# A change to a kernel

A Trainium2 kernel in raw Bass. Each change is traced through the code before it is run; then its result is given, and at the end why.

## The inputs

From the reference program:

~~~python
D_MODEL = 1024
BATCH = 1
SEQ = 512
DEPTH = 2
DEC_BATCH = 8
DEC_SEQ = 4
PAST_LEN = 256
PAGE_SIZE = 128
N_MIXERS = 2
N_ATTN_LAYERS = (DEPTH + 1) // 2
N_SSD_LAYERS = DEPTH // 2
DILATED_GROUPS = ((128, 1), (512, 4), (2048, 16))
ATTN_Q_HEADS = 16
ATTN_KV_HEADS = 4
HEAD_DIM = 128
ATTN_WIDTH = ATTN_Q_HEADS * HEAD_DIM
ATTN_KV_WIDTH = ATTN_KV_HEADS * HEAD_DIM
ATTN_SPLITS = [ATTN_WIDTH] * 3 + [ATTN_KV_WIDTH] * 3 + [ATTN_KV_WIDTH] * 3 + [ATTN_WIDTH]
ATTN_IN_DIM = sum(ATTN_SPLITS)
ROPE_THETA = 10000.0
SSD_D_INNER = 2 * D_MODEL
SSD_HEAD_DIM = 64
SSD_HEADS = SSD_D_INNER // SSD_HEAD_DIM
SSD_GROUPS = 4
SSD_HEADS_PER_GROUP = SSD_HEADS // SSD_GROUPS
SSD_STATE = 128
SSD_CONV = 4
SSD_CHUNK = 128
SSD_CONV_DIM = SSD_D_INNER + 2 * SSD_GROUPS * SSD_STATE
SSD_SPLITS = [SSD_D_INNER, SSD_CONV_DIM, SSD_HEADS]
SSD_IN_DIM = sum(SSD_SPLITS)
NORM_EPS = 1e-6
kernel_name = "hybrid_dilated_swa_mamba2_decoder_step"
_drawn_inputs = setup_inputs
def setup_inputs(seed: int = 0) -> dict:
    key = jax.random.key(seed)
    ks = jax.random.split(key, 20)
    f32 = jnp.float32
    def nrm(k, shape, scale):
        return scale * jax.random.normal(k, shape, f32)
    def kv_shape(win, batch, past):
        return (N_ATTN_LAYERS, batch, min(win, past), 2, ATTN_KV_HEADS, HEAD_DIM)
    dt0 = jnp.exp(jax.random.uniform(ks[15], (N_SSD_LAYERS, SSD_HEADS), f32,
                                     math.log(1e-3), math.log(1e-1)))
    return {
        "x_prompt": nrm(ks[0], (BATCH, SEQ, D_MODEL), 1.0),
        "x_sample": nrm(ks[1], (DEC_BATCH, DEC_SEQ, D_MODEL), 1.0),
        "cache_kv_w128": nrm(ks[2], kv_shape(DILATED_GROUPS[0][0], DEC_BATCH, PAST_LEN), 1.0),
        "cache_kv_w512": nrm(ks[3], kv_shape(DILATED_GROUPS[1][0], DEC_BATCH, PAST_LEN), 1.0),
        "cache_kv_w2048": nrm(ks[4], kv_shape(DILATED_GROUPS[2][0], DEC_BATCH, PAST_LEN), 1.0),
        "state_ssm": nrm(ks[5], (N_SSD_LAYERS, DEC_BATCH, SSD_HEADS, SSD_HEAD_DIM, SSD_STATE), 0.1),
        "state_conv": nrm(ks[6], (N_SSD_LAYERS, DEC_BATCH, SSD_CONV - 1, SSD_CONV_DIM), 1.0),
        "norm_pre": 1.0 + nrm(ks[7], (DEPTH, D_MODEL), 0.05),
        "norm_post": 1.0 + nrm(ks[8], (DEPTH, D_MODEL), 0.05),
        "attn_w_in": nrm(ks[9], (N_ATTN_LAYERS, D_MODEL, ATTN_IN_DIM), D_MODEL ** -0.5),
        "attn_w_out": nrm(ks[10], (N_ATTN_LAYERS, ATTN_WIDTH, D_MODEL), ATTN_WIDTH ** -0.5),
        "ssd_w_in": nrm(ks[11], (N_SSD_LAYERS, D_MODEL, SSD_IN_DIM), D_MODEL ** -0.5),
        "ssd_conv_w": nrm(ks[12], (N_SSD_LAYERS, SSD_CONV, SSD_CONV_DIM), SSD_CONV ** -0.5),
        "ssd_conv_b": nrm(ks[13], (N_SSD_LAYERS, SSD_CONV_DIM), 0.02),
        "ssd_dt_bias": dt0 + jnp.log(-jnp.expm1(-dt0)),
        "ssd_a_log": jnp.log(jax.random.uniform(ks[14], (N_SSD_LAYERS, SSD_HEADS), f32, 1.0, 16.0)),
        "ssd_d": 1.0 + nrm(ks[16], (N_SSD_LAYERS, SSD_HEADS), 0.1),
        "ssd_norm_w": 1.0 + nrm(ks[17], (N_SSD_LAYERS, SSD_D_INNER), 0.05),
        "ssd_w_out": nrm(ks[18], (N_SSD_LAYERS, SSD_D_INNER, D_MODEL), SSD_D_INNER ** -0.5),
    }
def setup_inputs(seed=0):
    import zlib
    import numpy as np
    out = dict(_drawn_inputs(seed))
    spreads = {}
    factors = {}
    for name, (base, spread) in spreads.items():
        noise = np.random.default_rng([zlib.crc32(name.encode()), seed]).standard_normal(out[name].shape)
        drawn = base * np.exp(spread * noise) if base else spread * noise
        out[name] = __import__('jax').numpy.asarray(drawn.astype(out[name].dtype))
    for name, factor in factors.items():
        out[name] = (out[name] * factor).astype(out[name].dtype)
    return out
~~~

## The kernel

This version passes the check below. Parts that the changes do not touch are left out, as marked.

~~~python
from contextlib import ExitStack
import numpy as np
import concourse.bass as bass
from concourse import mybir
F32 = mybir.dt.float32
F32R = mybir.dt.float32r
ALU = mybir.AluOpType
ACT = mybir.ActivationFunctionType
AX = mybir.AxisListType.X
P = 128
D = 1024
KD = D // P
SEQ = 512
NB, NT = 8, 4
NS = NB * NT
TOK = SEQ + NS
HALF = TOK // 2
# ... lines 18 to 20 left out
HD = 128
NG = 4
# ... lines 23 to 27 left out
KI = INNER // P
EPS = 1e-6
# ... lines 30 to 33 left out
    def sb(self, name, shape, dt=F32):
        return self.ctx.enter_context(self.nc.sbuf_tensor(f"{self.tag}_{name}", shape, dt))
# ... lines 36 to 78 left out
def norm_phase(nc, tag, xt, ident, ident_dram, uhi, ulo, pre, src, ring, w_dram, w_at):
    w, whi, wlo = ring
    with ExitStack() as ctx:
        m = Mem(nc, ctx, tag)
        w_pre = m.sb("w_pre", [P, D])
        normed = m.sb("normed", [P, 2, D])
# ... lines 85 to 91 left out
        squares, mean_ready, inv_ready, rstd_ready = \
            (m.sem(n) for n in ("squares", "mean_ready", "inv_ready", "rstd_ready"))
# ... lines 94 to 172 left out
def mix_phase(nc, tag, w_out, y_dram, xt, x_src, ident, post, dst, pre=None, uhi=None, ulo=None):
    with ExitStack() as ctx:
# ... lines 175 to 184 left out
        YS = 8
# ... lines 186 to 191 left out
        normed = w[:, 0, :].rearrange("p (s d) -> p s d", s=2)
# ... lines 193 to 202 left out
        cleared, squares = m.sem("cleared"), m.sem("squares")
        weighted, weighted_last = m.sem("weighted"), m.sem("weighted_last")
        stat_step, inv_ready, rstd_ready = m.sem("stat_step"), m.sem("inv_ready"), m.sem("rstd_ready")
# ... lines 206 to 472 left out
UNITS = {0: [[(1, 0), (1, 1), (2, 1), (2, 2)], [(3, 2), (3, 3), (0, 0)]],
# ... lines 474 to 509 left out
def attention_phase(nc, uhi, ulo, ident, ring, w_in_dram, tables, caches, y_dram, p_kv, s_kv):
    w, whi, wlo = ring
    plan = ATTN
    with ExitStack() as ctx:
# ... lines 514 to 592 left out
        y_stored = m.sem("y_stored")
        caches_copied = m.sem("caches_copied")
        block = ctx.enter_context(nc.Block())
        def bank(st, item):
            return small[st.place(item)[0]]
# ... lines 598 to 693 left out
        def _(pe):
# ... lines 695 to 712 left out
            def small_item(st, g, item):
# ... lines 714 to 740 left out
                elif what in ("SC", "SN"):
# ... lines 742 to 745 left out
                    for w_ in range(NW):
                        for ni in range(4):
                            pair = (4 * s + ni) // 2
                            if what == "SC":
                                at = (0, P, 3 * P)[w_]
                                cols = (P, 2 * P, 64)[w_]
# ... lines 752 to 838 left out
        def _(act):
# ... lines 840 to 881 left out
            def stage(st):
                for t in range(TILES):
# ... lines 884 to 887 left out
                    for item, g in st.items(t):
# ... lines 889 to 939 left out
                        elif item[0] == "PT":
                            n = HEADS.index(item)
                            act.wait_ge(head_done, len(HEADS) * g + max(n - 1, 0))
                            cols = len(UNITS[item[2]][item[3]]) * P
# ... lines 944 to 955 left out
        def _(dve):
# ... lines 957 to 1072 left out
            def stage(st):
                h = st.head
                for t in range(TILES):
# ... lines 1076 to 1078 left out
                    for item, g in st.items(t):
                        if item[0] == "S":
                            mask_and_top(st, g, item)
                        elif item[0] == "KT" and item[2] % 2 == 1:
# ... lines 1083 to 1086 left out
                            dve.tensor_copy(keys_t[:, ni, :], bank(st, item)[:, 0:CW]).then_inc(keys_odd_ready, 1)
# ... lines 1088 to 1114 left out
        def _(pool):
# ... lines 1116 to 1120 left out
            def stage(st):
                g = st.head
                for t in range(TILES if g is not None else 0):
# ... lines 1124 to 1145 left out
                    pool.tensor_tensor(dst, a, b, ALU.add).then_inc(qk_ready, 1)
# ... lines 1147 to 1149 left out
                    pool.tensor_tensor(new, a, b, ALU.add).then_inc(qk_ready, 1)
            all_groups(pool, ATTN, stage)
XBC = 6
HG = 8
NHEADS = NG * HG
PD = 64
GW = HG * PD
ST = 128
TAPS = 4
PRE = TAPS - 1
WIDE = SEQ + PRE + NB * (NT + PRE)
COMP = WIDE - PRE
# ... lines 1162 to 1166 left out
def channel(t, e):
    if t == B_AT:
        return INNER + e * ST
# ... lines 1170 to 1209 stand in the diff
                     (17, ("AT",)), (18, ("AS",)), (18, ("AD",)), (18, ("BN", 0)), (18, ("BN", 1))):
        events.append((at, 1, item, 0 if item[0] != "BN" else -1))
    return [(at, item, e) for at, _, item, e in sorted(events, key=lambda v: v[:2])]
SSD_EVENTS = ssd_events()
SLOTS = SSD_EVENTS[-1][0] + 1
BANKED = ("PAR", "DT", "TD", "NW", "AC", "AT", "AS", "CB", "BT", "CS", "BS", "HT", "TB", "TX", "X", "YD", "OS", "ST", "HN", "YO",
# ... lines 1216 to 1219 left out
def ssd_phase(nc, uhi, ulo, ident, w_in_dram, tables, params, states, y_dram, p_out, s_out_dram, scratch):
# ... lines 1221 to 1223 left out
    s_ssm, s_conv = s_out_dram
    acs_p_dram, acs_s_dram, b_diag_dram = scratch
    with ExitStack() as ctx:
# ... lines 1227 to 1229 left out
        own = m.sb("own", [NS, NB])
        sel = m.sb("sel", [P, NS])
        ones = m.sb("ones", [P, P])
# ... lines 1233 to 1235 left out
        nw_col = m.sb("nw_col", [P, KI])
# ... lines 1237 to 1246 left out
        raw = m.sb("raw", [P, 2, WIDE])
        conv = m.sb("conv", [P, 2, WIDE])
        tails = m.sb("tails", [P, 2, XBC, TAIL])
        tail_rows = m.sb("tail_rows", [TAIL, XBC * P])
        xbc = m.sb("xbc", [P, 2, XBC, TOK])
# ... lines 1252 to 1259 left out
        c_own = m.sb("c_own", [P, NB * (NS + NT)])
        x_rows = m.sb("x_rows", [P, 2, GW])
        x_end = m.sb("x_end", [P, 2, GW])
        bc = m.sb("bc", [P, 2, HG, P])
        decay = m.sb("decay", [P, 2, HG, P])
        grown = m.sb("grown", [P, 2, 4, P])
        to_end = m.sb("to_end", [P, 2, HG])
        chunk_decay = m.sb("chunk_decay", [P, 2, HG])
        decay_rows = m.sb("decay_rows", [P, 4, NB])
        state = m.sb("state", [P, GW])
        state_rows = m.sb("state_rows", [P, 4 * ST])
        h0 = m.sb("h0", [P, 4, NB, ST])
        h0_t = m.sb("h0_t", [P, 4, GW])
        tmp = m.sb("tmp", [P, GW])
        own_te = tmp[0:NS, 0:HG * NB].rearrange("p (h n) -> p h n", h=HG)
        y = m.sb("y", [P, 2, 4, TOK])
        var = m.sb("var", [P, TOK])
        spare = y[:, 1].rearrange("p j t -> p (j t)")
        n_all = TT * NHEADS
        wd = spare[:, 0:KD * NHEADS].rearrange("p (k n) -> p k n", k=KD)
# ... lines 1280 to 1298 left out
        raw_ready, past_ready, tap0_ready, conv_ready, xbc_ready, tail_ready = \
            s("raw_ready"), s("past_ready"), s("tap0_ready"), s("conv_ready"), s("xbc_ready"), s("tail_ready")
        z_ready = s("z_ready")
# ... lines 1302 to 1305 left out
        seg_ready, te_ready, decay_ready, grown_ready = s("seg_ready"), s("te_ready"), s("decay_ready"), s("grown_ready")
        te_step, te_s_ready = s("te_step"), s("te_s_ready")
        weights_ready, x_rows_ready, x_end_ready = s("weights_ready"), s("x_rows_ready"), s("x_end_ready")
        x_hi_ready, x_lo_ready = s("x_hi_ready"), s("x_lo_ready")
        state_ready, diag_ready, off_ready, y_added = s("state_ready"), s("diag_ready"), s("off_ready"), s("y_added")
# ... lines 1311 to 1318 stand in the diff
            return RING.index((item, e))
        def bank(item, e):
            return small[ring(item, e) % BANKS]
# ... lines 1322 to 1349 left out
        def _(sp):
# ... lines 1351 to 1355 left out
            def load_par(e):
                for k, n in RUNS:
                    lo, hi, at = k * P, (k + n) * P, slice(channel(k, e), channel(k, e) + n * P)
                    past = state_conv[0].rearrange("n k c -> (n k) c")[:, at]
                    sp.dma_start(par_rows[0:NB * PRE, lo:hi], past).then_inc(par_in, 16)
                    sp.dma_start(par_rows[NB * PRE:NB * PRE + TAPS, lo:hi], conv_w[0][:, at]).then_inc(par_in, 16)
                    sp.dma_start(par_rows[NB * PRE + TAPS:PAR, lo:hi], conv_b[:, at]).then_inc(par_in, 16)
            def load_h0(e, j):
                src = state_ssm[0].rearrange("n h p s -> (h p) n s")[GW * e + P * j:GW * e + P * (j + 1)]
                sp.dma_start(h0[:, j], src).then_inc(h0_in, 16)
# ... lines 1366 to 1383 left out
            sp.dma_start(b_diag_dram[0:3 * NS * NB * ST].rearrange("(p c) -> p c", p=P),
                         decay[:, 0].rearrange("p h i -> p (h i)")[:, 0:3 * NS * NB * ST // P]).then_inc(diag_out, 16)
            for j in range(4):
                load_h0(0, j)
            for _, item, e in SSD_EVENTS:
# ... lines 1389 to 1397 left out
                elif what == "AD":
                    sp.wait_ge(acs_f_ready, 2)
                    sp.dma_start(acs_p_dram.rearrange("c h i -> h c i"),
                                 acs_f[:, 0:SEQ].rearrange("h (c i) -> h c i", c=LAST)).then_inc(acs_out, 16)
                    sp.dma_start(acs_s_dram, acs_f[:, SEQ:TOK]).then_inc(acs_out, 16)
                elif what == "BN":
# ... lines 1404 to 1409 left out
                    else:
                        sp.wait_ge(grown_ready, n - 1)
# ... lines 1412 to 1418 left out
                elif what == "BC":
                    n = 5 * e + item[1]
                    sp.wait_ge(grown_ready, n - 1)
                    src = acs_p_dram[CHUNKS[item[1]], HG * e:HG * (e + 1)].rearrange("h i -> (h i)")
                    sp.dma_start(bc[:, n % 2].rearrange("p h i -> p (h i)"), bcast_rows(src)).then_inc(bc_in[n % 2], 16)
                elif what == "BD":
# ... lines 1425 to 1428 left out
                    for part, src in enumerate((b_hi, b_lo, b_hi)):
# ... lines 1430 to 1432 left out
                        for t in range(NT):
                            sp.dma_start(diag[:, t, 0:ST], src[t:NS:NT, :].bitcast(F32)).then_inc(diag_out, 16)
                elif what == "BL":
                    sp.wait_ge(diag_out, 16 + 16 * 3 * NT * (e + 1))
                    sp.wait_ge(h0_new, 8 * e)
                    sp.dma_start(b_parts[:, :].bitcast(F32), b_diag_dram[0:3 * NS * NB * ST].rearrange("(r c) -> r c", r=3 * NS)) \
                        .then_inc(diag_in, 16)
                elif what == "TO":
                    sp.wait_ge(tails_ready, 2 * e + 2)
                    for k, n in RUNS:
                        lo, hi, at = k * P, (k + n) * P, slice(channel(k, e), channel(k, e) + n * P)
                        sp.dma_start(p_conv[0, 0][:, at], tail_rows[0:PRE, lo:hi]).then_inc(tails_stored, 16)
# ... lines 1445 to 1454 stand in the diff
                        load_h0(e + 1, j)
                elif what == "FD":
                    sp.wait_ge(final_ready, e + 1)
                    sp.dma_start(p_ssm[0, 0].rearrange("h p s -> (h p) s")[GW * e:GW * (e + 1)]
# ... lines 1459 to 1467 stand in the diff
        @block.tensor
        def _(pe):
            def turn(out, ins, one):
                return pe.matmul(out, ins, one, is_transpose=True, start=True, stop=True)
            def project(i, q):
                r = i % PAIR
                if q == 0:
                    pe.wait_ge(wlo_ready, i + 1)
                    if i >= PAIR:
                        if SSD_TILES[i - PAIR][0] == "C":
                            pe.wait_ge(raw_ready, conv_index(i - PAIR) + 1)
                        else:
                            pe.wait_ge(z_ready, z_index(i - PAIR) + 1)
# ... lines 1481 to 1489 left out
            def from_old(e, half):
# ... lines 1491 to 1494 left out
                pe.wait_ge(h0_t_ready, 8 * e + 4 * half + 4)
# ... lines 1496 to 1500 left out
            def banked(item, e):
# ... lines 1502 to 1539 left out
                elif what == "CB":
                    pe.wait_ge(xbc_ready, XBC * e + C_AT + 1)
# ... lines 1542 to 1557 left out
                elif what == "TB":
                    pe.wait_ge(tail_ready, XBC * e + 4)
                    for j in range(4):
                        last = turn(b[0:TAIL, j * P:(j + 1) * P], tails[:, e % 2, j, :], ident[:, :])
                elif what == "TX":
                    pe.wait_ge(tail_ready, XBC * e + XBC)
                    for j in range(2):
                        last = turn(b[0:TAIL, j * P:(j + 1) * P], tails[:, e % 2, 4 + j, :], ident[:, :])
                elif what == "X":
                    c = CHUNKS[k]
                    pe.wait_ge(xbc_ready, XBC * e + XBC)
# ... lines 1569 to 1596 left out
                elif what == "HN":
# ... lines 1598 to 1600 left out
                    j, half = k // 2, k % 2
                    last = pe.matmul(b[:, :], x_parts[:, j * P:(j + 1) * P], b_parts[:, half * 512:(half + 1) * 512],
                                     start=True, stop=True)
                elif what == "FS":
                    pe.wait_ge(state_ready, 4 * e + 4)
# ... lines 1606 to 1615 stand in the diff
                if slot < 4 * NTILES:
                    project(slot // 4, slot % 4)
# ... lines 1618 to 1625 left out
        def _(act):
# ... lines 1627 to 1631 left out
            def raw_out(i):
                n = conv_index(i)
                if n >= 2:
                    act.wait_ge(conv_ready, 3 * (n - 1))
# ... lines 1636 to 1638 left out
                act.activation(to[:, PRE + HALF:PRE + SEQ], x[:, 1, 0:SEQ - HALF], ACT.Copy)
                new = to[:, PRE + SEQ:WIDE].rearrange("p (n k) -> p n k", n=NB)[:, :, PRE:PRE + NT]
                act.activation(new, x[:, 1, SEQ - HALF:HALF].rearrange("p (n k) -> p n k", n=NB), ACT.Copy) \
                    .then_inc(raw_ready, 1)
            def first_tap(i):
# ... lines 1644 to 1650 stand in the diff
                _, e, t = SSD_TILES[i]
                n = conv_index(i)
                if t == 0 and e >= 2:
# ... lines 1654 to 1661 stand in the diff
                _, e, j = SSD_TILES[i]
                if j == 0 and e:
                    act.wait_ge(var_ready, 2 * e)
                act.activation(two(z[:, j, :]), halves(proj[:, i % PAIR]), ACT.Silu).then_inc(z_ready, 1)
            def tile(i):
                act.wait_ge(proj_ready, i + 1)
                if SSD_TILES[i][0] == "C":
                    if i == 0:
                        act.wait_ge(zeroed, 1)
                    raw_out(i)
                else:
# ... lines 1673 to 1680 stand in the diff
                act.activation(dst[0:PD], src[0:PD, 0::2], ACT.Exp)
                return act.activation(dst[PD:P], src[PD:P, 1::2], ACT.Exp)
            def sample_decay(e):
                n = 5 * e
                b = bc[:, n % 2].rearrange("p h i -> p (h i)")[:, 0:HG * NS].rearrange("p (h i) -> p h i", h=HG)
                act.wait_ge(seg_ready, n + 1)
                x = decay[0:NS, n % 2, :, 0:NS]
                act.activation(x, x, ACT.Exp).then_inc(decay_ready, 1)
                if e:
                    act.wait_ge(h0_scaled, 8 * e)
                    act.wait_ge(off_ready, 4 * e - 1)
                last_tokens = b.rearrange("p h (n t) -> p h n t", t=NT)[:, :, :, NT - 1]
                both(decay_rows[:, :, :], last_tokens)
                both(grown[:, n % 2, :, 0:NS], b).then_inc(grown_ready, 1)
            def chunk_decays(e, k):
                n, c = 5 * e + k, CHUNKS[k]
                act.wait_ge(seg_ready, n + 1)
                if n >= 2:
                    act.wait_ge(x_end_ready, n - 1)
                act.activation(to_end[:, n % 2, :], decay[:, n % 2, :, P - 1], ACT.Exp).then_inc(te_ready, 1)
                act.wait_ge(te_ready, 4 * e + k)
                x = decay[:, n % 2].rearrange("p h i -> p (h i)")
                act.activation(x, x, ACT.Exp).then_inc(decay_ready, 1)
                if c == 0:
                    act.sem_inc(grown_ready, 1)
                    return
                act.wait_ge(state_ready, 4 * e + k - 2)
                act.wait_ge(off_ready, 4 * e + {2: 1, 3: 0, 4: 2}[k])
                act.activation(chunk_decay[:, n % 2, :], bc[:, n % 2, :, P - 1], ACT.Exp)
                both(grown[:, n % 2], bc[:, n % 2]).then_inc(grown_ready, 1)
            for i in range(PAIR):
                w_high(i)
# ... lines 1713 to 1715 left out
            for _, item, e in SSD_EVENTS:
                what = item[0]
# ... lines 1718 to 1723 stand in the diff
                        act.wait_ge(conv_ready, 3 * XBC * (e - 1))
                    act.activation(par[:, e % 2].rearrange("p t k -> p (t k)"), bank(item, e)[:, 0:XBC * PAR], ACT.Copy) \
# ... lines 1726 to 1733 left out
                elif what == "NW":
                    filled(act, item, e)
                    act.activation(nw_col[:, :], bank(item, e)[:, 0:KI], ACT.Copy).then_inc(nw_ready, 1)
# ... lines 1737 to 1743 left out
                elif what == "AT":
                    filled(act, item, e)
                    act.activation(acs_f[:, 0:SEQ], bank(item, e)[0:NHEADS, :], ACT.Copy).then_inc(acs_f_ready, 1)
                elif what == "AS":
                    filled(act, item, e)
                    act.activation(acs_f[:, SEQ:TOK], bank(item, e)[0:NHEADS, 0:NS], ACT.Copy).then_inc(acs_f_ready, 1)
# ... lines 1750 to 1755 left out
                elif what == "BS":
                    filled(act, item, e)
                    if e:
                        act.wait_ge(diag_out, 16 + 16 * 3 * NT * e)
                    act.activation(b_hi[:, :], bank(item, e)[0:NS, 0:ST], ACT.Copy).then_inc(b_hi_ready, 1)
                elif what == "HT":
# ... lines 1762 to 1766 left out
                    act.activation(h0_t[:, k % 4, :], bank(item, e)[:, :], ACT.Copy).then_inc(h0_t_ready, 1)
# ... lines 1768 to 1771 left out
                elif what == "TB":
# ... lines 1773 to 1775 left out
                    act.activation(tail_rows[:, 0:4 * P], bank(item, e)[0:TAIL, :], ACT.Copy).then_inc(tails_ready, 1)
                elif what == "TX":
                    filled(act, item, e)
                    act.activation(tail_rows[:, 4 * P:], bank(item, e)[0:TAIL, 0:2 * P], ACT.Copy).then_inc(tails_ready, 1)
                elif what == "X":
# ... lines 1781 to 1785 left out
                    act.activation(x_rows[0:r, n % 2, :], bank(item, e)[0:r, :], ACT.Copy).then_inc(x_rows_ready, 1)
                elif what == "XP":
                    act.wait_ge(x_end_ready, 5 * e + 1)
                    if e:
                        act.wait_ge(h0_new, 8 * e)
# ... lines 1791 to 1798 left out
                elif what == "FS":
                    filled(act, item, e)
# ... lines 1801 to 1811 stand in the diff
            def then(ins):
                nonlocal steps
# ... lines 1814 to 1843 left out
            def tap(i, k):
                _, e, t = SSD_TILES[i]
                n = conv_index(i)
                if k == 1:
# ... lines 1848 to 1856 stand in the diff
            dve.wait_ge(setup_act, 1)
            then(dve.tensor_tensor(wdlo[:, :, :], wd, wdhi[:, :, :].bitcast(F32), ALU.subtract))
            then(dve.memset(sp_a, 0.0))
            for _, item, e in SSD_EVENTS:
# ... lines 1861 to 1872 left out
                elif what == "CB":
# ... lines 1874 to 1877 left out
                    dve.tensor_tensor(cb[:, :, :], bank(item, e)[:, :].rearrange("p (c i) -> p c i", c=LAST),
                                      tri[:, :].unsqueeze(1).broadcast_to([P, LAST, P]), ALU.mult).then_inc(cb_ready, 1)
                elif what == "CS":
                    filled(dve, item, e)
                    dve.tensor_tensor(cb_s[:, :], bank(item, e)[0:NS, 0:NS], tri_s[:, :], ALU.mult).then_inc(cs_ready, 1)
                elif what == "CM":
                    dve.wait_ge(xbc_ready, XBC * e + C_AT + 1)
                    if e:
                        dve.wait_ge(off_done, 2 * e)
                    dve.tensor_copy(c_own[:, :].rearrange("p (n x) -> p n x", n=NB)[:, :, 0:NT],
                                    xbc[:, e % 2, C_AT, SEQ:TOK].rearrange("p (n t) -> p n t", n=NB)).then_inc(cm_ready, 1)
# ... lines 1889 to 1892 left out
                elif what == "SG":
# ... lines 1894 to 1902 left out
                    for h in range(HG):
# ... lines 1904 to 1908 left out
                        last = dve.tensor_scalar(decay[0:r, n % 2, h, 0:r], b, acs[0:r, c, at:at + 1],
                                                 dt_log[0:r, c, at:at + 1], ALU.subtract, ALU.min)
                    last.then_inc(seg_ready, 1)
                elif what == "TE":
                    n = 5 * e
                    dve.wait_ge(decay_ready, n + 1)
                    if e:
                        dve.wait_ge(y_added, 4 * e)
                    dve.tensor_tensor(own_te, decay[0:NS, n % 2, :, NT - 1:NS:NT], own[:, :].unsqueeze(1).broadcast_to([NS, HG, NB]),
                                      ALU.mult).then_inc(te_step, 1)
                    dve.wait_ge(te_step, e + 1)
                    if n >= 2:
                        dve.wait_ge(x_end_ready, n - 1)
                    dve.tensor_reduce(to_end[0:NS, n % 2, :], own_te, AX, ALU.add).then_inc(te_s_ready, 1)
                elif what == "WT":
                    n, c = 5 * e + k, CHUNKS[k]
                    dve.wait_ge(decay_ready, n + 1)
                    if k == 0:
                        dve.wait_ge(cs_ready, e + 1)
                        x = decay[0:NS, n % 2, :, 0:NS]
                        dve.tensor_tensor(x, x, cb_s[:, :].unsqueeze(1).broadcast_to([NS, HG, NS]), ALU.mult) \
# ... lines 1930 to 1939 left out
                elif what == "YD":
                    n, c = 5 * e + k, CHUNKS[k]
# ... lines 1942 to 1948 stand in the diff
                        last = dve.scalar_tensor_tensor(out=y[:, e % 2, j, span[c]], in0=xbc[:, e % 2, X_AT + j, span[c]],
                                                        scalar=d_col[:, at:at + 1], in1=bank(item, e)[:, j * r:(j + 1) * r],
                                                        op0=ALU.mult, op1=ALU.add)
                    last.then_inc(diag_ready, 1)
                elif what in ("OS", "YO"):
                    n = 5 * e + (0 if what == "OS" else k)
                    cols = 4 * (NS if what == "OS" else P)
                    filled(dve, item, e)
                    dve.wait_ge(grown_ready, n + 1)
                    u = 4 * e + (0 if what == "OS" else k - 1)
                    if u:
                        dve.wait_ge(y_added, u)
                    if what == "OS":
                        dve.wait_ge(te_s_ready, e + 1)
                        by = grown[:, n % 2, :, 0:NS]
                        dve.tensor_tensor(tmp[:, 0:cols].rearrange("p (j t) -> p j t", j=4),
                                          bank(item, e)[:, 0:cols].rearrange("p (j t) -> p j t", j=4), by, ALU.mult) \
                            .then_inc(off_ready, 1)
                    else:
                        by = grown[:, n % 2].rearrange("p j i -> p (j i)")
                        dve.tensor_tensor(tmp[:, :], bank(item, e)[:, :], by, ALU.mult).then_inc(off_ready, 1)
                elif what == "ST":
                    n, c = 5 * e + k, CHUNKS[k]
                    filled(dve, item, e)
                    if c == 0:
                        if e:
                            dve.wait_ge(final_ready, e)
                        dve.tensor_copy(state[:, :], bank(item, e)[:, :]).then_inc(state_ready, 1)
                    else:
                        dve.wait_ge(grown_ready, n + 1)
# ... lines 1979 to 1985 left out
                elif what == "HN":
                    j, half = k // 2, k % 2
                    filled(dve, item, e)
                    dve.wait_ge(h0_scaled, 8 * e + k + 1)
# ... lines 1990 to 2014 stand in the diff
            def w_low(i):
# ... lines 2016 to 2018 left out
            def past(i):
# ... lines 2020 to 2025 left out
                runs = raw[:, n % 2, PRE + SEQ:WIDE].rearrange("p (n k) -> p n k", n=NB)
                pool.tensor_copy(runs[:, :, 0:PRE], par[:, e % 2, t, 0:NB * PRE].rearrange("p (n k) -> p n k", n=NB)) \
                    .then_inc(past_ready, 1)
            def keep_tail(i):
# ... lines 2030 to 2035 left out
                runs = x[:, PRE + SEQ:WIDE].rearrange("p (n k) -> p n k", n=NB)
# ... lines 2037 to 2041 left out
            for _, item, e in SSD_EVENTS:
# ... lines 2043 to 2051 left out
                elif what == "XE":
                    n, r = 5 * e + k, ROWS[CHUNKS[k]]
                    pool.wait_ge(x_rows_ready, n + 1)
                    if k == 0:
                        pool.wait_ge(te_s_ready, e + 1)
# ... lines 2057 to 2069 left out
                elif what == "YA":
                    u, c = 4 * e + max(k - 1, 0), CHUNKS[k]
                    pool.wait_ge(off_ready, u + 1)
                    pool.wait_ge(diag_ready, 5 * e + k + 1)
# ... lines 2074 to 2080 stand in the diff
                        pool.wait_ge(h0_t_ready, 8 * e + 8)
# ... lines 2082 to 2087 stand in the diff
    ssd_params = (x["ssd_conv_w"], x["ssd_conv_b"], x["ssd_dt_bias"][0], x["ssd_a_log"][0], x["ssd_d"][0], x["ssd_norm_w"])
    source = (x["x_prompt"][0], x["x_sample"].rearrange("n t d -> (n t) d"))
# ... lines 2090 to 2113 left out
def tables():
    half = HD // 2
# ... lines 2116 to 2121 left out
    def ones(ok):
# ... lines 2123 to 2173 left out
~~~

## The check

Each version is built for the chip and then run in the instruction-level simulator with its race detector on. The run must end, and the outputs must be finite and agree with the reference within bounds. A version can fail by a data race, a semaphore race, a deadlock, NaN or inf, wrong values, a read of memory that it has not written, or a refusal by the build. The simulator fills memory that was never written with NaN and refuses most reads of bytes that still belong to an earlier tile. The race detector takes semaphore waits and drains, with what follows from them, as order. Queue order serves between TensorE's matmuls and transposes, except in the row-tile case below; on another engine it does not order a compute instruction's write after an earlier compute instruction's read, whatever the distance. It also counts as data races, when nothing orders them, two engines on one PSUM bank and 32-partition quadrant, reads included; two matmuls from different row tiles of one tiling mode into one bank and quadrant; and two Pool instructions in which different Q7 cores both read or both write the same 16 partitions, the cores being counted from each operand's start partition. A wait on an engine's compute instruction covers its earlier compute instructions. Most reads of SBUF or PSUM bytes last written under another tensor's name are refused, padding included.

## Change 1, to the kernel above

~~~diff
--- before.py
+++ after.py
@@ -1170,40 +1170,48 @@
     if t == C_AT:
         return INNER + NG * ST + e * ST
     return e * GW + (t - X_AT) * P
-SSD_TILES = [tile for e in range(NG) for tile in [("C", e, t) for t in range(XBC)] + [("Z", e, j) for j in range(4)]]
+SSD_TILES = ([("C", 0, t) for t in range(XBC)] + [("Z", 0, 0), ("Z", 0, 1)] + [("C", 1, t) for t in range(XBC)] +
+             [("Z", 0, 2), ("Z", 0, 3)] + [("C", 2, t) for t in range(XBC)] + [("Z", 1, j) for j in range(4)] +
+             [("C", 3, t) for t in range(XBC)] + [("Z", 2, j) for j in range(4)] + [("Z", 3, j) for j in range(4)])
 NTILES = len(SSD_TILES)
 def ssd_columns(kind, e, t):
     return e * GW + t * P if kind == "Z" else INNER + channel(t, e)
 CHUNKS = (LAST, 0, 1, 2, 3)
 SCAN = [
-    (0, ("CB",)), (0, ("BT",)), (0, ("CM",)), (0, ("SG", 0)), (1, ("CS",)), (1, ("BS",)), (1, ("SG", 1)),
-    (1, ("HT", 0)), (2, ("BD",)), (2, ("TE",)), (2, ("HT", 1)), (3, ("HT", 2)), (3, ("BC", 2)), (4, ("HT", 3)),
-    (4, ("TB",)), (5, ("BL",)), (5, ("BC", 3)), (6, ("OF", 0)), (6, ("HT", 4)), (7, ("HT", 5)), (8, ("HT", 6)), (8, ("TX",)),
-    (9, ("HT", 7)), (9, ("X", 0)), (9, ("WT", 0)), (10, ("XE", 0)), (10, ("X", 1)), (10, ("WT", 1)), (11, ("OF", 1)),
-    (11, ("TO",)), (12, ("XE", 1)), (12, ("XP",)), (12, ("YD", 0)), (13, ("OC",)), (13, ("YD", 1)), (14, ("OS",)), (14, ("YA", 0)),
-    (14, ("ST", 1)), (14, ("SG", 2)), (15, ("SG", 3)),
-    (15, ("HN", 0)), (16, ("X", 2)), (16, ("WT", 2)), (16, ("HN", 1)), (17, ("BC", 4)), (17, ("XE", 2)), (17, ("HN", 2)),
-    (18, ("YO", 2)), (18, ("HN", 3)), (19, ("YD", 2)), (19, ("HN", 4)), (19, ("YA", 2)), (20, ("ST", 2)), (20, ("HN", 5)),
-    (21, ("X", 3)), (21, ("WT", 3)), (21, ("HN", 6)), (22, ("XE", 3)), (22, ("HN", 7)), (22, ("SG", 4)), (23, ("YO", 3)),
-    (24, ("YD", 3)), (24, ("YA", 3)), (24, ("HD",)), (25, ("ST", 3)), (25, ("BN", 0)), (25, ("BN", 1)), (26, ("X", 4)), (26, ("WT", 4)),
-    (27, ("XE", 4)), (28, ("YO", 4)), (29, ("YD", 4)), (29, ("YA", 4)), (30, ("ST", 4)), (33, ("FS",)), (34, ("HL",)), (36, ("FD",)),
+    (-16, ("SG", 0)), (-14, ("TE",)), (-10, ("SG", 1)),
+    (0, ("CB",)), (0, ("CM",)), (1, ("BC", 2)), (1, ("BC", 3)), (1, ("BT",)), (1, ("HT", 0)), (2, ("CS",)), (2, ("BS",)),
+    (3, ("WT", 0)), (3, ("HT", 1)), (3, ("BD",)), (4, ("WT", 1)), (4, ("HT", 2)), (5, ("HT", 3)), (6, ("OF", 0)),
+    (6, ("X", 0)), (6, ("BL",)), (7, ("HT", 4)), (7, ("XE", 0)), (7, ("X", 1)), (8, ("XP",)), (8, ("HT", 5)), (8, ("XE", 1)),
+    (8, ("YD", 0)), (9, ("HT", 6)), (9, ("YD", 1)), (10, ("SG", 2)), (10, ("HT", 7)), (10, ("ST", 1)), (11, ("SG", 3)),
+    (11, ("OF", 1)), (11, ("OC",)), (11, ("X", 2)), (11, ("HS", 0)), (12, ("BC", 4)), (12, ("WT", 2)), (12, ("TB",)), (12, ("XE", 2)),
+    (13, ("HN", 0)), (13, ("HS", 1)), (13, ("OS",)), (13, ("YA", 0)), (14, ("YO", 2)), (14, ("YD", 2)), (14, ("YA", 2)),
+    (14, ("HS", 2)), (15, ("HN", 1)), (15, ("HD", 0)), (15, ("ST", 2)), (15, ("BN", 0)), (16, ("SG", 4)), (16, ("HS", 3)), (16, ("WT", 3)),
+    (16, ("X", 3)), (17, ("HN", 2)), (17, ("XE", 3)), (18, ("HS", 4)), (19, ("HN", 3)), (19, ("HD", 1)), (19, ("YO", 3)),
+    (20, ("YD", 3)), (20, ("YA", 3)), (20, ("HS", 5)), (20, ("WT", 4)), (20, ("BN", 1)), (21, ("HN", 4)), (21, ("ST", 3)), (22, ("X", 4)),
+    (22, ("TX",)), (22, ("HS", 6)), (23, ("XE", 4)), (23, ("HN", 5)), (23, ("HD", 2)), (24, ("TO",)), (24, ("HS", 7)),
+    (25, ("YO", 4)), (25, ("HN", 6)), (26, ("YD", 4)), (26, ("YA", 4)), (27, ("ST", 4)), (27, ("HN", 7)), (27, ("HD", 3)),
+    (29, ("FS",)), (31, ("FD",)), (31, ("HL",)),
 ]
-SCAN_AT = (24, 64, 104, 144)
-SCAN_LEN = (40, 40, 40, 28)
-FINISH = [(0, ("G",)), (2, ("SUM", 0)), (2, ("SUM", 1)), (4, ("FN",)), (5, ("YS",))]
-FINISH_AT = (58, 98, 138, 170)
-PAR_AT = (1, 20, 60, 100)
+SCAN_AT = (24, 58, 92, 128)
+SCAN_LEN = (34, 34, 36, 32)
+GATE_AT = ((56, 57, 59, 63), (93, 95, 99, 103), (131, 135, 139, 143), (157, 157, 158, 159))
+FINISH = [(1, ("ZA",)), (2, ("SUM", 0)), (2, ("SUM", 1)), (4, ("FN", 0)), (4, ("YS", 0)), (5, ("FN", 1)), (5, ("YS", 1))]
+FINISH_AT = (64, 104, 144, 160)
+PAR_AT = (1, 20, 50, 88)
 def ssd_events():
     events = []
     for i in range(NTILES):
         events.append((4 * i + 3, 0, ("E", i), None))
         if SSD_TILES[i][0] == "C":
-            for k in range(1, TAPS):
-                events.append((4 * i + 3 + k, 2, ("TAP", i, k), None))
+            events += [(4 * i + 5, 2, ("TAP", i, 1), None), (4 * i + 5, 2, ("TAP", i, 2), None),
+                       (4 * i + 6, 2, ("TAP", i, 3), None), (4 * i + 6, 3, ("SILU", i), None)]
     for e in range(NG):
         events.append((PAR_AT[e], 1, ("PAR",), e))
         for at, item in SCAN:
-            events.append((SCAN_AT[e] + at * SCAN_LEN[e] // 40, 1, item, e))
+            at = SCAN_AT[e] + at * SCAN_LEN[e] // 40
+            events.append((max(at, 20), 1, item, e))
+        for j in range(4):
+            events.append((GATE_AT[e][j], 1, ("G", j), e))
         for at, item in FINISH:
             events.append((FINISH_AT[e] + at, 1, item, e))
     for at, item in ((4, ("DT", 0)), (5, ("DT", 1)), (7, ("TD",)), (9, ("SOFT",)), (10, ("NW",)), (17, ("AC",)),
@@ -1311,8 +1319,8 @@
         h0_scaled, h0_new, h0_stored = s("h0_scaled"), s("h0_new"), s("h0_stored")
         tails_ready, tails_stored = s("tails_ready"), s("tails_stored")
         final_ready, final_stored = s("final_ready"), s("final_stored")
-        gated, squares, var_ready, inv_ready, rstd_ready, normed, y_stored = \
-            s("gated"), s("squares"), s("var_ready"), s("inv_ready"), s("rstd_ready"), s("normed"), s("y_stored")
+        gated, squares, z_summed, var_ready, inv_ready, rstd_ready, normed, y_stored = \
+            s("gated"), s("squares"), s("z_summed"), s("var_ready"), s("inv_ready"), s("rstd_ready"), s("normed"), s("y_stored")
         block = ctx.enter_context(nc.Block())
         span = [slice(c * P, c * P + ROWS[c]) for c in range(TT)]
         def ring(item, e):
@@ -1445,10 +1453,10 @@
                         sp.dma_start(s_conv[0].rearrange("n k c -> (n k) c")[:, at], tail_rows[PRE:TAIL, lo:hi]) \
                             .then_inc(tails_stored, 16)
                 elif what == "HD":
-                    for j in range(4):
-                        sp.wait_ge(h0_new, 8 * e + 2 * j + 2)
-                        sp.dma_start(s_ssm[0].rearrange("n h p s -> (h p) n s")[GW * e + P * j:GW * e + P * (j + 1)], h0[:, j]) \
-                            .then_inc(h0_stored, 16)
+                    j = item[1]
+                    sp.wait_ge(h0_new, 8 * e + 2 * j + 2)
+                    sp.dma_start(s_ssm[0].rearrange("n h p s -> (h p) n s")[GW * e + P * j:GW * e + P * (j + 1)], h0[:, j]) \
+                        .then_inc(h0_stored, 16)
                 elif what == "HL" and e + 1 < NG:
                     sp.wait_ge(h0_stored, 16 * 4 * (e + 1))
                     for j in range(4):
@@ -1459,9 +1467,11 @@
                                  .rearrange("(j q) s -> q j s", q=P),
                                  state_rows[:, :].rearrange("p (j s) -> p j s", j=4)).then_inc(final_stored, 16)
                 elif what == "YS":
-                    sp.wait_ge(normed, 4 * (e + 1))
-                    sp.dma_start(y_dram[4 * e:4 * e + 4].rearrange("k p t -> p k t"), y[:, e % 2]).then_inc(y_stored, 16)
-            sp.wait_ge(y_stored, 16 * NG)
+                    half = slice(item[1] * HALF, (item[1] + 1) * HALF)
+                    sp.wait_ge(normed, 8 * e + 4 * item[1] + 4)
+                    sp.dma_start(y_dram[4 * e:4 * e + 4].rearrange("k p t -> p k t")[:, :, half], y[:, e % 2, :, half]) \
+                        .then_inc(y_stored, 16)
+            sp.wait_ge(y_stored, 32 * NG)
             sp.wait_ge(h0_stored, 16 * 4 * NG)
             sp.wait_ge(final_stored, 16 * NG)
             sp.wait_ge(tails_stored, 16 * 2 * len(RUNS) * NG)
@@ -1606,10 +1616,14 @@
                     for j in range(4):
                         last = turn(b[:, j * P:(j + 1) * P], state[:, j * P:(j + 1) * P], ident[:, :])
                 elif what == "SUM":
-                    pe.wait_ge(squares, e + 1)
-                    for j in range(4):
-                        last = pe.matmul(b[:, 0:HALF], ones[:, :], z[:, j, k * HALF:(k + 1) * HALF],
-                                         start=(j == 0), stop=(j == 3))
+                    if e == NG - 1:
+                        for j in range(4):
+                            pe.wait_ge(squares, 4 * e + j + 1)
+                            last = pe.matmul(b[:, 0:HALF], ones[:, :], z[:, j, k * HALF:(k + 1) * HALF],
+                                             start=(j == 0), stop=(j == 3))
+                    else:
+                        pe.wait_ge(z_summed, 3 * e + 3)
+                        last = pe.matmul(b[:, 0:HALF], ones[:, :], z[:, 0, k * HALF:(k + 1) * HALF], start=True, stop=True)
                 last.then_inc(full[n % BANKS], 1)
             at = 0
             for slot in range(SLOTS):
@@ -1644,7 +1658,7 @@
                 _, e, t = SSD_TILES[i]
                 n = conv_index(i)
                 act.wait_ge(past_ready, n + 1)
-                act.activation(conv[:, 0, 0:COMP], raw[:, n % 2, 0:COMP], ACT.Identity,
+                act.activation(conv[:, n % 2, 0:COMP], raw[:, n % 2, 0:COMP], ACT.Identity,
                                scale=par[:, e % 2, t, NB * PRE:NB * PRE + 1],
                                bias=par[:, e % 2, t, PAR - 1:PAR]).then_inc(tap0_ready, 1)
             def silu(i):
@@ -1654,8 +1668,8 @@
                     act.wait_ge(diag_ready, 5 * (e - 1))
                     act.wait_ge(off_ready, 4 * (e - 1))
                 act.wait_ge(conv_ready, 3 * n + 3)
-                act.activation(xbc[:, e % 2, t, 0:SEQ], conv[:, 1, 0:SEQ], ACT.Silu)
-                runs = conv[:, 1, SEQ + PRE:WIDE].rearrange("p (n k) -> p n k", n=NB)
+                act.activation(xbc[:, e % 2, t, 0:SEQ], conv[:, n % 2, 0:SEQ], ACT.Silu)
+                runs = conv[:, n % 2, SEQ + PRE:WIDE].rearrange("p (n k) -> p n k", n=NB)
                 act.activation(xbc[:, e % 2, t, SEQ:TOK].rearrange("p (n k) -> p n k", n=NB), runs[:, :, 0:NT], ACT.Silu) \
                     .then_inc(xbc_ready, 1)
             def z_out(i):
@@ -1673,8 +1687,6 @@
                     z_out(i)
                 if i + PAIR < NTILES:
                     w_high(i + PAIR)
-                if i and SSD_TILES[i - 1][0] == "C":
-                    silu(i - 1)
                 if SSD_TILES[i][0] == "C":
                     first_tap(i)
             def both(dst, src):
@@ -1718,6 +1730,8 @@
                 k = item[1] if len(item) > 1 else None
                 if what == "E":
                     tile(k)
+                elif what == "SILU":
+                    silu(k)
                 elif what == "PAR":
                     filled(act, item, e)
                     if e >= 2:
@@ -1801,11 +1815,12 @@
                     act.wait_ge(off_ready, 4 * e + 1)
                     act.activation(state_rows[:, :], bank(item, e)[:, :], ACT.Copy).then_inc(final_ready, 1)
                 elif what == "G":
-                    act.wait_ge(gated, e + 1)
-                    act.activation(z[:, :, :], y[:, e % 2], ACT.Square).then_inc(squares, 1)
-                elif what == "SUM" and k == 1:
-                    act.wait_ge(inv_ready, e + 1)
-                    act.activation(var[:, :], var[:, :], ACT.Sqrt).then_inc(rstd_ready, 1)
+                    act.wait_ge(gated, 4 * e + k + 1)
+                    act.activation(z[:, k, :], y[:, e % 2, k], ACT.Square).then_inc(squares, 1)
+                elif what == "FN":
+                    x = var[:, k * HALF:(k + 1) * HALF]
+                    act.wait_ge(inv_ready, 2 * e + k + 1)
+                    act.activation(x, x, ACT.Sqrt).then_inc(rstd_ready, 1)
         @block.vector
         def _(dve):
             steps = 0
@@ -1848,9 +1863,10 @@
                     dve.wait_ge(tap0_ready, n + 1)
                 else:
                     dve.wait_ge(conv_ready, 3 * n + k - 1)
-                dve.scalar_tensor_tensor(out=conv[:, k % 2, 0:COMP], in0=raw[:, n % 2, k:k + COMP],
+                x = conv[:, n % 2, 0:COMP]
+                dve.scalar_tensor_tensor(out=x, in0=raw[:, n % 2, k:k + COMP],
                                          scalar=par[:, e % 2, t, NB * PRE + k:NB * PRE + k + 1],
-                                         in1=conv[:, (k - 1) % 2, 0:COMP], op0=ALU.mult, op1=ALU.add).then_inc(conv_ready, 1)
+                                         in1=x, op0=ALU.mult, op1=ALU.add).then_inc(conv_ready, 1)
             dve.memset(raw[:, :, :], 0.0).then_inc(zeroed, 1)
             dve.memset(decay[:, 0], 0.0).then_inc(zeroed, 1)
             then(dve.memset(c_own[:, :], 0.0))
@@ -1942,7 +1958,7 @@
                     r = ROWS[c]
                     filled(dve, item, e)
                     if e >= 2 and k == 0:
-                        dve.wait_ge(y_stored, 16 * (e - 1))
+                        dve.wait_ge(y_stored, 32 * (e - 1))
                     dve.wait_ge(shifted, 3)
                     for j in range(4):
                         at = 4 * e + j
@@ -1990,25 +2006,25 @@
                     x = h0[:, j, 4 * half:4 * half + 4, :].rearrange("p n s -> p (n s)")
                     dve.tensor_tensor(x, x, bank(item, e)[:, :], ALU.add).then_inc(h0_new, 1)
                 elif what == "G":
-                    dve.wait_ge(z_ready, 4 * e + 4)
+                    dve.wait_ge(z_ready, 4 * e + k + 1)
                     dve.wait_ge(y_added, 4 * e + 4)
                     dve.wait_ge(diag_ready, 5 * e + 5)
-                    dve.tensor_tensor(y[:, e % 2], y[:, e % 2], z[:, :, :], ALU.mult).then_inc(gated, 1)
+                    dve.tensor_tensor(y[:, e % 2, k], y[:, e % 2, k], z[:, k, :], ALU.mult).then_inc(gated, 1)
                 elif what == "SUM":
                     filled(dve, item, e)
                     if e:
-                        dve.wait_ge(normed, 4 * e)
-                    dve.tensor_scalar(var[:, k * HALF:(k + 1) * HALF], bank(item, e)[:, 0:HALF], 1.0 / GW, EPS, ALU.mult, ALU.add) \
-                        .then_inc(var_ready, 1)
-                    if k == 1:
-                        dve.wait_ge(var_ready, 2 * e + 2)
-                        dve.reciprocal(var[:, :], var[:, :]).then_inc(inv_ready, 1)
+                        dve.wait_ge(normed, 8 * e)
+                    x = var[:, k * HALF:(k + 1) * HALF]
+                    dve.tensor_scalar(x, bank(item, e)[:, 0:HALF], 1.0 / GW, EPS, ALU.mult, ALU.add).then_inc(var_ready, 1)
+                    dve.wait_ge(var_ready, 2 * e + k + 1)
+                    dve.reciprocal(x, x).then_inc(inv_ready, 1)
                 elif what == "FN":
-                    dve.wait_ge(rstd_ready, e + 1)
+                    half = slice(k * HALF, (k + 1) * HALF)
+                    dve.wait_ge(rstd_ready, 2 * e + k + 1)
                     dve.wait_ge(nw_ready, 1)
                     for j in range(4):
-                        dve.scalar_tensor_tensor(out=y[:, e % 2, j, :], in0=y[:, e % 2, j, :],
-                                                 scalar=nw_col[:, 4 * e + j:4 * e + j + 1], in1=var[:, :],
+                        dve.scalar_tensor_tensor(out=y[:, e % 2, j, half], in0=y[:, e % 2, j, half],
+                                                 scalar=nw_col[:, 4 * e + j:4 * e + j + 1], in1=var[:, half],
                                                  op0=ALU.mult, op1=ALU.mult).then_inc(normed, 1)
         @block.gpsimd
         def _(pool):
@@ -2074,7 +2090,7 @@
                     yc = y[:, e % 2, :, span[c]]
                     pool.tensor_tensor(yc, yc, tmp[:, 0:4 * ROWS[c]].rearrange("p (j t) -> p j t", j=4), ALU.add) \
                         .then_inc(y_added, 1)
-                elif what == "HN":
+                elif what == "HS":
                     j, half = k // 2, k % 2
                     if k == 0:
                         pool.wait_ge(grown_ready, 5 * e + 1)
@@ -2082,6 +2098,12 @@
                     x = h0[:, j, 4 * half:4 * half + 4, :]
                     pool.tensor_tensor(x, x, decay_rows[:, j, 4 * half:4 * half + 4].unsqueeze(2).broadcast_to([P, 4, ST]),
                                        ALU.mult).then_inc(h0_scaled, 1)
+                elif what == "ZA" and e < NG - 1:
+                    pool.wait_ge(squares, 4 * e + 4)
+                    pool.tensor_tensor(z[:, 0, :], z[:, 0, :], z[:, 1, :], ALU.add).then_inc(z_summed, 1)
+                    pool.tensor_tensor(z[:, 2, :], z[:, 2, :], z[:, 3, :], ALU.add).then_inc(z_summed, 1)
+                    pool.wait_ge(z_summed, 3 * e + 2)
+                    pool.tensor_tensor(z[:, 0, :], z[:, 0, :], z[:, 2, :], ALU.add).then_inc(z_summed, 1)
 def build(nc, x, t, out, scratch):
     y_dram, h_dram, hs_dram, *ssd_scratch = scratch
     pre, post = x["norm_pre"], x["norm_post"]
~~~

### Trace

1. The diff, hunk by hunk.
- SSD_TILES is interleaved. SCAN, SCAN_AT, SCAN_LEN, FINISH, FINISH_AT and PAR_AT are retimed, and GATE_AT is new. SILU, G(j), HS, HD(j), FN(k), YS(k) and ZA become events.
- `z_summed` is a new semaphore.
- SP: HD stores one j per event, and YS stores halves of y (`normed`, `y_stored` at 32 per group).
- PE: SUM reads z[:, 0] after `z_summed`, or four z slices for the last group.
- ACT: `first_tap` and `silu` use conv[:, n%2], silu gets its own event, Square works per j, and Sqrt works per half of var.
- DVE: taps run in place, G per j, SUM and FN per half, and the y_stored wait doubles.
- Pool: HS replaces HN, and ZA adds z slices.

2. Tiles. C0 is 0..5, Z(0,0..1) is 6..7, C1 is 8..13, Z(0,2..3) is 14..15, C2 is 16..21, Z1 is 22..25, C3 is 26..31, Z2 is 32..35 and Z3 is 36..39. E falls at slot 4i+3. The Z order still counts e*4+j, so `z_ready >= 4*e+k+1` names the right tile. Gates: e=0 at 56, 57, 59, 63 against E at 27, 31, 59, 63. For e=1 the E events are at 91, 95, 99, 103; for e=3 the last is 159 against gate 159, and E has priority 0. Closed.

3. Is z overwritten while still read? `z_out` waits `var_ready >= 2*e` at j=0. For e=1 that is 2: both SUM drains, hence both matmuls, hence ZA. E(36) at 147 needs var_ready 6, with SUM of e=2 at 146. ZA needs squares 12, from gates 131..143. Pool's third add waits `3*e+2`; PE waits `3*e+3`. Each Pool operand starts at partition 0, so cores keep their own partitions. Closed.

4. var and y halves. Each group adds 8 to `normed`, 2 to inv_ready and 2 to rstd_ready. SUM waits `8*e`; SP waits `8*e+4` and `8*e+8`. FN overwrites y after Square read it: squares leads through ZA and PE to the filled bank, then DVE. YD at e=2 waits y_stored 32, the two stores of e=0. Stores of e=1 need FN on DVE at 108, behind that YD at 99, so they cannot supply this count. The end waits 128 = 8 stores of 16. Closed.

5. In-place conv. Tap k waits `conv_ready 3n+k-1`, and the first waits tap0. Does ACT's `first_tap(n)` overwrite what ACT's `silu(n-2)` reads with no wait? SILU(n-2) is at 4i-2 for adjacent tiles, and `raw_out(n-1)` at 4i-1 comes after it. A Pool keep_tail(n-1) that waits raw_ready n and precedes past(n) would close it through `past_ready`. The waits inside keep_tail and past are left out; nothing printed shows a break. The largest index silu reads is 567, below COMP=568.

6. Reuse by tile order. silu of e=2 starts at 70 and needs diag_ready 5 and off_ready 4, due at 46 and 45. e=3 starts at 110, with scan 1's last YD at 80. PAR at 50 needs conv_ready 18, reached near 26. Closed.

7. Early SG. For e=0, -14, -12 and -9 give 10, 12 and 15, raised to 20 in list order; BN is at 18. For e=1, SG 0 is at 44, TE at 46 and SG 1 at 49. TE waits y_added 4; e=0's YA 4 is at 46 and its DVE suppliers precede TE in the stable sort. sample_decay(1) waits h0_scaled 8 (HS 7 at 44) and off_ready 3 (YO 3 at 40). These close.

8. Now SG 2. The old list had OS at 14 before SG 2 at 14. The new list has `(10, ("SG", 2)), (10, ("HT", 7))`, then `(11, ("OF", 1))`, and only at 13 `("OS",)`. ACT's chunk_decays is unchanged: after decay_ready it does `act.wait_ge(off_ready, 4 * e + {2: 1, 3: 0, 4: 2}[k])`. For e=0, k=2 that is off_ready 1. The first off_ready increment is DVE's OS. Which ACT event calls chunk_decays?

9. The calling line is left out. For k=0, TE's `decay_ready` wait on DVE needs sample_decay at or before the early TE, so it cannot wait for WT 0. SG 1 moved to -10 and BC 3 to 1, where SP waits grown_ready 2 from chunk_decays(0,1). Both fit a call at SG, as does the old position of SG 2 directly behind OS. A call at WT 2 (12) is not excluded.

10. Running it with the call at SG. At slot 32 ACT enters chunk_decays(0,2): seg_ready 3 comes, te_ready and decay_ready advance, state_ready 0 passes, then off_ready 1 blocks. HT 7 is also at slot 32, behind SG 2 by the stable sort, so ACT has copied HT 0..6 and h0_t_ready stands at 7.

11. PE reaches OF 1 at slot 33. from_old has `pe.wait_ge(h0_t_ready, 8 * e + 4 * half + 4)`: for half=1, 8. It stands at 7 and PE stops. OS at slot 35 is later on PE, so its bank is never filled; DVE's OS begins with `filled(dve, item, e)`. So off_ready stays 0, ACT stays in chunk_decays, and HT 7 is never copied. The cycle is ACT (off_ready) to DVE OS to PE OS behind OF 1 to ACT HT 7. It holds on every schedule.

12. With a call at WT 2 instead, HT 7 and X 2 precede it on ACT, PE passes OF 1, and TB, HN 0 and OS can proceed; the cycle is gone. Of state_ready and off_ready, SG 3 needs only state_ready 1, from ST 1 at 10; SG 4 at 16 follows YO 2 at 14 and ST 2 at 15.

13. Weighing. The finish, gate and conv counts close or lack only a left-out line. The one printed order that turns against a printed wait is SG 2 before HT 7, OF 1 and OS. If ACT runs chunk_decays at SG, as the early placements suggest, the run stops in the first group. The forecast is a deadlock, with doubt over that unseen call.

Verdict before the run: it deadlocks (chance of passing: 38 in 100).

### Result

The version deadlocked.

~~~text
DeadlockException: Deadlock detected!
simulate(): machine quiescent with 25 timeline(s) still parked — deadlock:
  Core 0: ACT waits for DVE, DVE waits for PE, PE waits for ACT.
  The program has branches, so an instruction said to be still to come may never run.
  Core 0: ACT is stuck at I-11373 (Activation, kernel.py:1721): sd_off_ready (Sem157) is 0 and must be >= 1. DVE I-12328 (TensorTensor, kernel.py:1980) would add 1, but comes 3 instructions after I-12323, where DVE is stuck; 15 more instructions would add to it.
  Core 0: DV
~~~

## Trying a fix

Steps 8 to 11: ACT I-11373 needs off_ready 1, DVE's OS I-12328 supplies it; the text is cut. SG 2 belongs behind OS, followed by WT 2, XE 2, BC 4. Likewise TE of group 2 (slot 79) needs y_added 8, behind YD 4 of group 1 (slot 80).

~~~diff
--- before.py
+++ after.py
@@ -1179,11 +1179,12 @@
 CHUNKS = (LAST, 0, 1, 2, 3)
 SCAN = [
-    (-16, ("SG", 0)), (-14, ("TE",)), (-10, ("SG", 1)),
+    (-15, ("SG", 0)), (-13, ("TE",)), (-10, ("SG", 1)),
     (0, ("CB",)), (0, ("CM",)), (1, ("BC", 2)), (1, ("BC", 3)), (1, ("BT",)), (1, ("HT", 0)), (2, ("CS",)), (2, ("BS",)),
     (3, ("WT", 0)), (3, ("HT", 1)), (3, ("BD",)), (4, ("WT", 1)), (4, ("HT", 2)), (5, ("HT", 3)), (6, ("OF", 0)),
     (6, ("X", 0)), (6, ("BL",)), (7, ("HT", 4)), (7, ("XE", 0)), (7, ("X", 1)), (8, ("XP",)), (8, ("HT", 5)), (8, ("XE", 1)),
-    (8, ("YD", 0)), (9, ("HT", 6)), (9, ("YD", 1)), (10, ("SG", 2)), (10, ("HT", 7)), (10, ("ST", 1)), (11, ("SG", 3)),
-    (11, ("OF", 1)), (11, ("OC",)), (11, ("X", 2)), (11, ("HS", 0)), (12, ("BC", 4)), (12, ("WT", 2)), (12, ("TB",)), (12, ("XE", 2)),
-    (13, ("HN", 0)), (13, ("HS", 1)), (13, ("OS",)), (13, ("YA", 0)), (14, ("YO", 2)), (14, ("YD", 2)), (14, ("YA", 2)),
+    (8, ("YD", 0)), (9, ("HT", 6)), (9, ("YD", 1)), (10, ("HT", 7)), (10, ("ST", 1)),
+    (11, ("OF", 1)), (11, ("OC",)), (11, ("X", 2)), (11, ("HS", 0)), (12, ("TB",)),
+    (13, ("HN", 0)), (13, ("HS", 1)), (13, ("OS",)), (13, ("YA", 0)), (13, ("SG", 2)), (13, ("SG", 3)),
+    (13, ("BC", 4)), (13, ("WT", 2)), (13, ("XE", 2)), (14, ("YO", 2)), (14, ("YD", 2)), (14, ("YA", 2)),
     (14, ("HS", 2)), (15, ("HN", 1)), (15, ("HD", 0)), (15, ("ST", 2)), (15, ("BN", 0)), (16, ("SG", 4)), (16, ("HS", 3)), (16, ("WT", 3)),
     (16, ("X", 3)), (17, ("HN", 2)), (17, ("XE", 3)), (18, ("HS", 4)), (19, ("HN", 3)), (19, ("HD", 1)), (19, ("YO", 3)),
~~~

ACT now copies HT 7, X 2 and TB before it waits for OS, and the order of banked items is unchanged. At -13, TE of group 2 falls at slot 80, behind group 1's YD 4 and YA 4; SG 0 at -15 falls at 78, behind HS 7. The early SG 0 and in-place taps still rest on left-out waits, so a race or another stall may yet show. Chance of passing: 66 in 100.

The patched version passed the check.

The run shows that moving SG 2 and its followers behind OS, with the two early shifts, passes; it was not run on a chip. The patch cures the cycle but gives up part of the early SG 2 and SG 3. A separate tile for the samples' `grown`, with the off_ready wait for k=2 then dropped, should break that cycle too, but it would leave the early TE of group 2 in front of group 1's YD 4; it was not run. That ACT calls `chunk_decays` at SG rests on left-out lines. Neither the TE nor the SG 0 shift was tested alone.

## Why change 1 failed

The deciding rule comes from the code, waits against each engine's order. The k=2 wait guards `grown`: OS reads the slot `n % 2` that k=2 overwrites. Before the change HT 7 and OF 1 came earlier and OS stood ahead of SG 2. A chip would hang too, since the Trainium skill gives the ScalarE and VectorE queues as strict FIFO and PE's reordering only pulls weight loads ahead.

The trace in hindsight. Steps 8 to 11 decided it, step 11 by closing the circle. One detail of step 9 is false: the old SG 2 did not stand directly behind OS, since `(14, ("YA", 0))` and `(14, ("ST", 1))` lay between them; the forecast does not depend on it.

Steps 9 and 10 rested on the unseen call line, as stated there. The results agree with a call at SG. Step 12's other case, that with the call at WT 2 the cycle would be gone, was not run and also hangs on left-out bank waits. Step 11 does not mention that DVE meets HN 0 before OS.

Step 7 counted the early TE for group 1, where YD 4 and YA 4 of group 0 share its slot 46 and come first. For group 2 the lengths 34 and 36 round differently: -14 gives 79, and group 1's YD 4 gives 80. DVE would wait there for `y_added` 8, while Pool's YA 4 waits for the `diag_ready` 10 that DVE has yet to give. The failing run stopped in group 0 and never showed this. Step 13 is therefore false where it calls SG 2 before HT 7, OF 1 and OS the one printed order that turns against a printed wait: TE of group 2 before YD 4 of group 1 is another.

The patched version passed with in-place taps, so the conv question of step 5 showed no race in the check; the waits that close it remain left out.

To carry over. When a static event list is retimed, check each unchanged wait, including one that only guards a reused buffer slot, against the new order on every engine and for every group whose offsets round differently: whether its supplier now lies behind work that the waiting engine has still to do.
